# A change to a kernel

A Trainium2 kernel in Tile. Each change is traced through the code before it is run; then its result is given, and at the end why.

## The inputs

From the reference program:

~~~python
D_MODEL = 1024
BATCH = 1
SEQ = 1024
DEPTH = 1
CHUNK = 64
HEAD_DIM = 64
M_HEADS = 4
R_HEADS = 6
W_HEADS = 6
M_WIDTH = M_HEADS * HEAD_DIM
R_WIDTH = R_HEADS * HEAD_DIM
W_WIDTH = W_HEADS * HEAD_DIM
MIX_WIDTH = M_WIDTH + R_WIDTH + W_WIDTH
CONV_WIDTH = 4
W_LORA = 64
A_LORA = 64
G_LORA = 128
D_FF = -(-8 * D_MODEL // (3 * 256)) * 256
M_COLS = 4 * M_WIDTH + 2 * M_HEADS
R_COLS = 4 * R_WIDTH
W_COLS = 3 * W_WIDTH + W_LORA + A_LORA + G_LORA
P_COLS = M_COLS + R_COLS + W_COLS
RMS_EPS = 1e-6
HEAD_LN_EPS = 1e-5
RWKV_LN_EPS = 64e-5
ROPE_BASE = 10000.0
M_INIT = -1e30
kernel_name = "hybrid_mlstm_retention_rwkv7_trunk"
_first_inputs = setup_inputs
_narrow_inputs = setup_inputs
~~~

The reference program's inputs, by name, type and shape:

~~~text
x: float32 [1, 1024, 1024]
w_in: float32 [1, 1024, 3976]
ln1_g: float32 [1, 1024]
ln2_g: float32 [1, 1024]
lnf_g: float32 [1024]
m_conv: float32 [1, 4, 512]
m_b_i: float32 [1, 4]
m_b_f: float32 [1, 4]
m_ln_g: float32 [1, 256]
rw_mu: float32 [1, 1408]
rw_w0: float32 [1, 384]
rw_w_up: float32 [1, 64, 384]
rw_a0: float32 [1, 384]
rw_a_up: float32 [1, 64, 384]
rw_g_up: float32 [1, 128, 384]
rw_k_k: float32 [1, 384]
rw_k_a: float32 [1, 384]
rw_r_k: float32 [1, 384]
rw_ln_g: float32 [1, 384]
rw_ln_b: float32 [1, 384]
w_out: float32 [1, 1024, 1024]
w_gate: float32 [1, 1024, 2816]
w_up: float32 [1, 1024, 2816]
w_down: float32 [1, 2816, 1024]
~~~

## The kernel

This version passes the check below. Parts that the changes do not touch are left out, as marked.

~~~python
import math
from contextlib import ExitStack, nullcontext
from itertools import chain
import numpy as np
import concourse.bass as bass
import concourse.tile as tile
from concourse import mybir
from concourse._compat import with_exitstack
F32 = mybir.dt.float32
F32R = mybir.dt.float32r
AF = mybir.ActivationFunctionType
ALU = mybir.AluOpType
# ... lines 13 to 15 left out
P = 128
T = 1024
D = 1024
HF = 512
KT = 8
DH = 64
NC64 = 16
D_FF = 2816
FT = D_FF // P
# ... lines 25 to 38 left out
for _name, _w in (
    ("ident", 128), ("bones", 128), ("ind", 2), ("mask_k", 64), ("mask_r", 64), ("reset", 128), ("causal", 128), ("center", 128),
# ... lines 41 to 46 left out
def trunk_kernel(ctx: ExitStack, tc: tile.TileContext, a: dict, out: bass.AP):
    nc = tc.nc
    V, S, G, PE, SY = nc.vector, nc.scalar, nc.gpsimd, nc.tensor, nc.sync
    const = ctx.enter_context(tc.tile_pool(name="const", bufs=1))
# ... lines 51 to 53 left out
    wp = ctx.enter_context(tc.tile_pool(name="wp", bufs=1))
    ev = ctx.enter_context(tc.tile_pool(name="ev", bufs=4))
    ps_a = ctx.enter_context(tc.tile_pool(name="ps_a", bufs=3, space=PSUM))
# ... lines 57 to 59 left out
        return ps_a.tile([P, HF], F32, name="acc", tag="acc")
    def misc_tile():
        return ps_m.tile([P, HF], F32, name="misc", tag="misc")
# ... lines 63 to 69 left out
    def cc(name):
        lo, hi = CST[name]
        return cst[:, lo:hi]
    def split_hi(hi, src, scale=1.0):
        S.activation(hi, src, AF.Copy, scale=scale)
# ... lines 75 to 77 left out
        return wp.tile([P, 528], dtype, name=name, tag=name, bufs=bufs)[:, 0:k * n].rearrange("p (k c) -> p k c", k=k)
    def w_part(src):
        raw = w_tile(*src.shape[1:], "wraw", F32, WRAW)
# ... lines 81 to 83 left out
        hi, lo = (w_tile(*raw.shape[1:], n, F32R, WHL) for n in ("whi", "wlo"))
# ... lines 85 to 90 left out
        return split_parts([w_part(src[:, k:k + 4]) for k in (0, 4)], eng)
    def three(ps, w, xh, xl, ks=range(KT)):
        for k in ks:
            hi, lo = w[k]
            PE.matmul(ps, lhsT=hi, rhs=xh[:, k, :], start=(k == 0), stop=False)
            PE.matmul(ps, lhsT=hi, rhs=xl[:, k, :], start=False, stop=False)
            dense[0] = PE.matmul(ps, lhsT=lo, rhs=xh[:, k, :], start=False, stop=(k == KT - 1)).ins
    clock, events = [10.0], {}
# ... lines 99 to 104 stand in the diff
        live = [[0.0, None, g] for g in gens + sharing]
        holder = None
        while live:
            ready = [math.inf if (holder and s is not holder and s[2] in sharing) else
                     max(s[0], events.get(s[1], math.inf)) if s[1] else s[0] for s in live]
            clock[0] = max(clock[0], min(ready))
            s = next(s for s, r in zip(live, ready) if r <= clock[0])
            with nullcontext() if s[2] in sharing or dense[0] is None else tc.issue_after(dense[0]):
                got = next(s[2], None)
            if s is holder:
                holder = None
            if got is None:
                live.remove(s)
            elif isinstance(got, str):
# ... lines 119 to 126 left out
    def rms_stats(pool, acc, ntt, tag, dst):
        ps = misc_tile()
        for t in range(ntt):
            for j, s in enumerate(acc):
# ... lines 131 to 134 left out
    def rms_expand(ps, rstd, t0, n):
        for t in range(n):
            PE.matmul(ps[:, t * P:(t + 1) * P], lhsT=rstd[:, t0 + t:t0 + t + 1].broadcast_to([P, P]),
                      rhs=ident, start=True, stop=True)
    two = (0, 1)
    ym_dram = [dram.tile([HF, 256], F32, name=f"ym_dram{h}", tag=f"ym_dram{h}") for h in two]
    yw_dram = [dram.tile([2, P, HF], F32, name=f"yw_dram{h}", tag=f"yw_dram{h}") for h in two]
    gate_dram = [dram.tile([6, P, HF], F32, name=f"gate_dram{h}", tag=f"gate_dram{h}") for h in two]
    add_dram = [dram.tile([3, P, HF], F32, name=f"add_dram{h}", tag=f"add_dram{h}") for h in two]
    mqk_dram = [dram.tile([4, P, HF], F32, name=f"mqk_dram{h}", tag=f"mqk_dram{h}") for h in two]
    v_dram = [dram.tile([HF, 2048], F32, name=f"v_dram{h}", tag=f"v_dram{h}") for h in two]
# ... lines 146 to 150 left out
    def rows_of(q):
        return slice(q * 64, (q + 1) * 64)
    big = ctx.enter_context(tc.tile_pool(name="big", bufs=2))
    ph1 = ctx.enter_context(ExitStack())
    sb = ph1.enter_context(tc.tile_pool(name="sb", bufs=1, reuse_waits="tile"))
    at = ph1.enter_context(tc.tile_pool(name="at", bufs=1, reuse_waits="tile"))
    NT = 9
    LAT, CHAIN, INV, ATT, NORM, MIX = (1.2, 1.6), 3.4, 28.0, 4.0, 4.0, 1.6
    def tmp(shape=None, name="t"):
        t = sb.tile([P, 520], F32, name=name, tag="t", bufs=NT)
        if shape is None:
            return t[:, 0:HF]
        n = int(np.prod(shape[1:]))
        v = t[:shape[0], 0:n]
        if len(shape) == 3:
            v = v.rearrange("p (a b) -> p a b", b=shape[2])
        return v
# ... lines 168 to 199 left out
    hw0 = const.tile([P, 3], F32, name="hw0")
# ... lines 201 to 208 left out
        S.activation(hi, xt, AF.Copy, scale=vc("ln1_g", k))
# ... lines 210 to 212 left out
        xt, acc = raw[h][:, k, :], sums[h][k % 2]
# ... lines 214 to 235 left out
        S.copy(out=RS[:, h * HF:(h + 1) * HF], in_=ps)
# ... lines 237 to 252 left out
    def proj(*tiles, ws=None, between=iter(())):
        ws = ws or [load_w(a["w_cm"][idx], V) for idx, _ in tiles]
        for h in range(2):
            for (idx, done), w in zip(tiles, ws):
# ... lines 257 to 263 left out
                yield (PART, 0.0, True) if h == 0 or w is not ws[-1] else (PART, 0.0)
# ... lines 265 to 268 left out
    carries = sb.tile([P, 11], F32, name="carry", tag="carry")
    def shift_mix(idx, alloc_p, alloc_m, done):
        carry = carries[:, idx:idx + 1]
        def mix(h, ps):
# ... lines 273 to 281 left out
            S.activation(m, p[:, 1:HF + 1], AF.Copy, scale=omu[:, idx:idx + 1])
# ... lines 283 to 286 left out
    def take_wa(h, m):
        S.activation(m[0:64, :], m[0:64, :], AF.Tanh)
        wa.append(m)
    rkv = {}
    def rwkv_proj():
        rp = lambda: tmp((P, HF + 1), "rp")
        tiles = [shift_mix(0, rp, lambda: sb.tile([P, HF], F32, name="wa", tag="wa", bufs=2), take_wa)]
        for i in range(3):
            if i:
                yield f"taken{i - 1}"
            for n, j in (("r", 2), ("k", 5), ("v", 8)):
                def take(h, m, n=n, i=i):
                    rkv[n, i, h] = m
                    if n == "v":
                        signal(f"rkv{i}{h}", 1.5)
                tiles.append(shift_mix(j + i, rp, tmp, take))
            if i == 0:
                yield from proj(*tiles[:3], ws=first, between=x_steps())
                tiles = tiles[3:]
            for tile_ in tiles:
                yield from proj(tile_)
# ... lines 308 to 310 left out
    def rwkv_prep():
        for i in range(3):
            for h in range(2):
                yield f"rkv{i}{h}"
                if i:
                    yield f"chain{i - 1}{h}"
                yield from rwkv_half(i, h, *(rkv[n, i, h] for n in "rkv"))
    def rwkv_half(i, h, r, k, v):
        ch = slice(i * P, (i + 1) * P)
        pa = misc_tile()
        PE.matmul(pa, lhsT=up[64:128, ch], rhs=wa[h][64:128, :], start=True, stop=True)
        pw = misc_tile()
# ... lines 323 to 328 stand in the diff
        S.activation(t1, kk, AF.Square)
        pn = misc_tile()
        for t in range(4):
            PE.matmul(pn[:, 2 * t:2 * t + 2], lhsT=t1[:, t * P:(t + 1) * P], rhs=cc("ind"), start=True, stop=True)
        rn = sb.tile([P, 8], F32, name="rn", tag="rn")
        V.tensor_scalar(rn, pn[:, 0:8], 1e-24, None, ALU.max)
        G.tensor_tensor(rn, rn, neghalf[:, 0:8], ALU.pow)
        yield 2.6, 4.0
        S.activation(t1, th, AF.Identity, scale=hka[:, i:i + 1], bias=oka[:, i:i + 1])
        V.tensor_tensor(k, k, t1, ALU.mult)
        V.scalar_tensor_tensor(t1, in0=r, scalar=vc("r_k", i), in1=k, op0=ALU.mult, op1=ALU.mult)
        pb = misc_tile()
        PE.matmul(pb, lhsT=cc("bones"), rhs=t1, start=True, stop=True)
        V.tensor_tensor(t1, pb, v, ALU.mult)
        S.activation(t1, t1, AF.Identity, bias=vc("ln_b", i))
        SY.dma_start(out=add_dram[h][i], in_=t1)
        X = sb.tile([P, 8, 2, 64], F32, name="X", tag="X", bufs=2)
        pt = misc_tile()
        for t in range(4):
            PE.matmul(pt[:, t * P:(t + 1) * P], lhsT=v[:, t * P:(t + 1) * P], rhs=cc("center"), start=True, stop=True)
        p4 = pt.rearrange("p (t q d) -> p t q d", t=4, q=2)
        S.copy(out=X[64:128, 1::2, 0, :], in_=p4[64:128, :, 0, :])
# ... lines 351 to 358 stand in the diff
        er = tmp((P, 8, 65), "er")
        G.memset(er[:, :, 0:1], 1.0)
        S.activation(er[:, :, 1:65], c3(cs), AF.Exp, scale=-EDEC)
        ek = cs
        S.activation(ek, cs, AF.Exp, scale=EDEC)
        if h:
            signal(f"taken{i}", 3.0)
        yield 2.0, 6.0
        pe = misc_tile()
        for t in range(4):
            for q in range(2):
                PE.matmul(pe[rows_of(q), t * P:(t + 1) * P],
                          lhsT=rn[:, 2 * t + q:2 * t + q + 1].broadcast_to([P, 64]), rhs=ident,
# ... lines 372 to 375 left out
        E = big.tile([P, 8, 2, 256], F32, name="E", tag="E")
        kb = sb.tile([P, 8, 2, 64], F32, name="kb", tag="kb")
        for q in range(2):
            rows = rows_of(q)
            V.tensor_tensor(kb[rows, :, q, :], c3(th)[rows], c3(ek)[rows], ALU.mult)
            V.tensor_tensor(kb[rows, :, 1 - q, :], c3(k)[rows], c3(ek)[rows], ALU.mult)
            V.tensor_tensor(E[rows, :, q, 128:192], c3(kk)[rows], er[rows, :, 0:64], ALU.mult)
            G.tensor_tensor(E[rows, :, q, 192:256], c3(r)[rows], er[rows, :, 1:65], ALU.mult)
# ... lines 384 to 394 stand in the diff
                msk = cc("mask_k").unsqueeze(1).broadcast_to([P, 4, 64])
                V.tensor_tensor(E[orow, cs4, q, 192:256], g4[rows, :, 0:64], msk[rows], ALU.mult)
                V.tensor_tensor(E[orow, cs4, q, 128:192], g4[orow, :, 0:64], msk[orow], ALU.mult)
                V.tensor_tensor(E[:, cs4, q, 64:128], g4[:, :, 64:128],
                                cc("mask_r").unsqueeze(1).broadcast_to([P, 4, 64]), ALU.mult)
        dl = sb.tile([P, 8], F32, name="dl", tag="dl", bufs=3)
        G.tensor_copy(dl, er[:, :, 64])
        inv = rwkv_inverse_issue(i, h, E)
        hv_E[i, h] = E, inv
        signal(f"ab{i}{h}", 3.0)
        yield 2.2, 4.0
        V.tensor_tensor(kb, kb, er[:, :, 64:65].unsqueeze(3).broadcast_to([P, 8, 2, 64]), ALU.mult)
        for c0 in range(0, 8, 4):
            pt = misc_tile()
            for c in range(4):
                PE.transpose(out=pt[:, c * P:(c + 1) * P], in_=kb[:, c0 + c, :, :].rearrange("p a t -> p (a t)"),
                             identity=ident)
            S.copy(out=E[:, c0:c0 + 4, :, 0:64], in_=pt.rearrange("p (c q d) -> p c q d", c=4, q=2))
        hv[i, h] = dict(E=E, X=X, dl=dl)
        signal(f"prep{i}{h}", 1.0)
        yield 1.0, 1.0
    blk = lambda q, b: slice((1 - q) * 64 + b * 32, (1 - q) * 64 + b * 32 + 32)
    col = lambda b: slice(192 + b * 32, 224 + b * 32)
    lane = lambda g: slice(32 * g, 32 * g + 32)
    def rwkv_inverse_issue(i, h, E):
        ab_d = dram.tile([2, 2, 8, 32, 32], F32, name="ab_d", tag=f"ab_d{i}{h}")
        for q in range(2):
            for b in range(2):
                SY.dma_start(out=ab_d[b, q].rearrange("c s t -> s c t"), in_=E[blk(q, b), :, q, col(b)])
        return ab_d
    def rwkv_inverse():
        for i in range(3):
            for h in range(2):
                yield f"ab{i}{h}"
                E, ab_d = hv_E[i, h]
                MN = sb.tile([P, 32, 32], F32, name="MN", tag="MN")
                R = sb.tile([P, 8, 32], F32, name="R", tag="R")
                SY.dma_start(out=MN, in_=ab_d.rearrange("b q c s t -> (b q c) (s t)").unsqueeze(0).broadcast_to([4, 32, 1024]))
# ... lines 433 to 436 left out
                with late(V):
                    V.tensor_tensor(tv, mf[:, 34:34 + 15 * 66:66].unsqueeze(2).broadcast_to([P, 15, 32]), MN[:, 2:31:2], ALU.mult)
                V.tensor_tensor(MN[:, 1:30:2], MN[:, 1:30:2], tv, ALU.add)
                for u in range(1, 31, 2):
                    n, w = (u + 4) // 4, 31 - u
                    tv = sb.tile([P, 256], F32, name="rt", tag="tq", bufs=2)[:, 0:2 * n * w].rearrange("p (s j t) -> p s j t", j=2, t=w)
                    V.tensor_tensor(tv, R[:, 0:n, u:u + 2].unsqueeze(3).broadcast_to([P, n, 2, w]),
                                    MN[:, u:u + 2, u + 1:32].unsqueeze(1).broadcast_to([P, n, 2, w]), ALU.mult)
# ... lines 445 to 449 left out
                for g in range(4):
                    G.memset(rf[lane(g), g::36], 1.0)
                SY.dma_start(out=r_d.rearrange("b q c (j g) t -> g (b q c) j t", g=4), in_=R)
                T11, Q = (sb.tile([P, 8, 32], F32, name="tq", tag="tq", bufs=2) for _ in two)
                for q in range(2):
                    for b in range(2):
                        SY.dma_start(out=E[blk(q, b), :, q, col(b)], in_=r_d[b, q].rearrange("c s t -> s c t"))
                yield 0.0, 9.0
# ... lines 458 to 463 stand in the diff
                    for q in range(2):
                        PE.matmul(q3[blk(q, 1), c, :], lhsT=E[blk(q, 0), c, q, col(1)], rhs=T11[blk(q, 0), c, :],
                                  start=True, stop=True)
                for q in range(2):
                    S.copy(out=Q[blk(q, 1)], in_=q3[blk(q, 1)])
                for c in range(8):
                    for q in range(2):
                        PE.matmul(r3[blk(q, 0), c, :], lhsT=Q[blk(q, 1), c, :], rhs=E[blk(q, 1), c, q, col(1)],
                                  start=True, stop=True)
                for q in range(2):
                    S.copy(out=E[blk(q, 0), :, q, col(1)], in_=r3[blk(q, 0)])
                signal(f"inv{i}{h}", 2.5)
                yield 1.7, 3.0
    def rwkv_chain():
        for i in range(3):
            yield from rwkv_chain_pair(i)
    def rwkv_chain_pair(i):
        st = None
        for h in range(2):
            yield f"inv{i}{h}"
            yield f"prep{i}{h}"
            E, X, dl = (hv[i, h][n] for n in ("E", "X", "dl"))
            for c in range(8):
                if c == 7 and h == 0:
                    yield f"prep{i}1"
                if c % 4 == 0:
                    if len(yws) > 1:
                        yield f"out{len(yws) - 2}"
                    yw = sb.tile([P, 4, 64], F32, name="yw", tag="yw", bufs=2)
                    var = sb.tile([P, 4], F32, name="yvar", tag="yvar", bufs=2)
                first, last = h == 0 and c == 0, h == 1 and c == 7
                if first:
                    st = sb.tile([P, 64], F32, name="st", tag="st", bufs=2)
                    G.memset(st, 0.0)
                    for q in range(2):
                        G.memset(X[rows_of(q), 0, q, :], 0.0)
                chn = chain_tile()
                pm = sb.tile([P, 64], F32, name="pm", tag="pm", bufs=2)
                for q in range(2):
                    PE.matmul(chn[rows_of(1 - q), 0:64], lhsT=E[:, c, q, 128:192], rhs=X[:, c, q, :],
                              start=True, stop=True, skip_group_check=True)
                S.copy(out=pm, in_=chn[:, 0:64])
                yield 0.4, LAT[0]
                for q in range(2):
                    PE.matmul(chn[rows_of(q), 64:128], lhsT=E[rows_of(1 - q), c, q, 192:256], rhs=pm[rows_of(1 - q), :],
                              start=False, stop=True, skip_group_check=True)
                for q in range(2):
                    d, o = rows_of(q), rows_of(1 - q)
                    PE.matmul(chn[o, 192:256], lhsT=E[d, c, q, 192:256], rhs=st[d, :], start=False, stop=False,
                              skip_group_check=True)
# ... lines 514 to 516 left out
                for q in range(2):
                    if not last:
                        PE.matmul(chn[rows_of(q), 128:192], lhsT=E[:, c, q, 0:64], rhs=X[:, c, q, :], start=False, stop=True,
                                  skip_group_check=True)
                for q in range(2):
                    PE.matmul(chn[rows_of(1 - q), 192:256], lhsT=E[:, c, q, 64:128], rhs=X[:, c, q, :], start=False, stop=True,
                              skip_group_check=True)
                if not last:
                    nX, n = (X, c + 1) if c < 7 else (hv[i, 1]["X"], 0)
                    nst = sb.tile([P, 64], F32, name="st", tag="st", bufs=2)
# ... lines 527 to 551 left out
                    gate = lambda: sb.tile([P, 256], F32, name="gate", tag="gate", bufs=2)
# ... lines 553 to 578 left out
    def rwkv_gate():
        gup = a_tile("gup")
        SY.dma_start(out=gup, in_=a["g_up"])
        def take(h, s):
            S.activation(s, s, AF.Tanh, scale=0.5)
            V.tensor_scalar(s, s, 0.5, 0.5, ALU.mult, ALU.add)
            for i in range(3):
                pg = misc_tile()
                PE.matmul(pg, lhsT=gup[:, i * P:(i + 1) * P], rhs=s, start=True, stop=True)
                for w in range(2):
                    g = etmp(name="g")
                    S.activation(g, pg, AF.Copy, scale=1.0 if w else vc("ln_g", i))
                    SY.dma_start(out=gate_dram[h][3 * w + i], in_=g)
# ... lines 592 to 616 left out
    def tok_proj(g, ts=range(KT)):
# ... lines 618 to 630 left out
        for t in ts:
# ... lines 632 to 635 left out
                rot = at.tile([P, P], F32, name="rot", tag="rot", bufs=2)
# ... lines 637 to 647 left out
            elif g in (2, 3, 4):
                v4, o4 = (z.rearrange("p (h x d) -> p h x d", x=2, d=32) for z in (vt, o))
                cs = rot.rearrange("p (w x d) -> p w x d", w=2, x=2)
# ... lines 651 to 673 left out
    def a_tile(name, n=384, parts=P):
        return at.tile([P, 384], F32, name=name, tag="a", bufs=11)[0:parts, 0:n]
    def mlstm_gates():
# ... lines 677 to 684 left out
        V.scalar_tensor_tensor(t0, in0=gf, scalar=-1.0, in1=gf, op0=ALU.mult, op1=ALU.min)
        S.activation(t0, t0, AF.Exp)
        S.activation(t0, t0, AF.Ln, bias=1.0)
        V.scalar_tensor_tensor(t0, in0=gf, scalar=0.0, in1=t0, op0=ALU.min, op1=ALU.subtract)
        V.tensor_tensor_scan(gf, data0=ones, data1=t0, initial=0.0, op0=ALU.mult, op1=ALU.add)
        V.tensor_tensor(gg, gi, gf, ALU.subtract)
        V.tensor_tensor_scan(t1, data0=ones, data1=gg, initial=M_INIT, op0=ALU.mult, op1=ALU.max)
# ... lines 692 to 712 left out
        S.activation(gf, gf, AF.Exp, scale=-1.0)
        S.activation(gi, t1, AF.Exp, scale=-1.0, bias=mpl)
        S.activation(t0, gg, AF.Exp, bias=ng)
        V.tensor_scalar(t0, t0, 0.125, None, ALU.mult)
        dec = at.tile([32, 1], F32, name="dec", tag="dec")
        S.activation(dec, mpl, AF.Exp, bias=ng)
        d_d = dram.tile([32], F32, name="d_d", tag="d_d")
        SY.dma_start(out=d_d.unsqueeze(1), in_=dec)
        decr = at.tile([P, 8, 2], F32, name="decr", tag="decr")
        dfull = at.tile([P, 32], F32, name="dfull", tag="dfull")
        SY.dma_start(out=dfull, in_=d_d.unsqueeze(0).broadcast_to([P, 32]))
        dv = dfull.rearrange("r (c p q) -> r q c p", q=2, p=2)
        for q in range(2):
            S.copy(out=decr[rows_of(q)], in_=dv[rows_of(q), q])
        tok = at.tile([P, 4, 8, 4], F32, name="gtok", tag="gtok")
        pt = misc_tile()
        for w, z in enumerate((gg, gf, gi, t0)):
            PE.transpose(out=pt[:, w * 32:(w + 1) * 32], in_=z, identity=ident[0:32, 0:32])
        S.copy(out=tok, in_=pt[:, 0:P].rearrange("p (w c h) -> p w c h", w=4, c=8))
        mg.update(g_d=g_d, decr=decr, gs=tok[:, 0], emr=tok[:, 1], iw=tok[:, 2], sw=tok[:, 3])
    CS, RR = {}, {}
    def head_norm(y, n, eps, sq, gate):
        S.activation(sq, y, AF.Square)
        var = sb.tile([P, 8], F32, name="var", tag="var", bufs=2)[:, 0:n]
# ... lines 737 to 739 left out
    def norm_factor(y, var, n, eps):
        V.tensor_scalar(var, var, 1.0 / 64, eps, ALU.mult, ALU.add)
        G.tensor_tensor(var, var, neghalf[:, 0:n], ALU.pow)
        G.tensor_tensor(y, y, var.unsqueeze(2).broadcast_to([P, n, 64]), ALU.mult)
    def chunk_of(c):
        return c // 4, slice((c % 4) * P, (c % 4) * P + P)
    def mlstm_load(c):
        h2, sl = chunk_of(c)
        qT, kT = (a_tile("mq", 256).rearrange("p (k t) -> p k t", k=2) for _ in two)
        for z, k0 in ((qT, 0), (kT, 2)):
            SY.dma_start(out=z, in_=mqk_dram[h2][k0:k0 + 2, :, sl].rearrange("k p t -> p k t"))
        MV = a_tile("MV", 260).rearrange("p (h d) -> p h d", h=4)
# ... lines 752 to 754 left out
        for q in range(2):
            w = a_tile("w", 256).rearrange("p (h t) -> p h t", h=2)
            SY.dma_start(out=w, in_=mg["g_d"][4 * c + q:4 * c + 4:2, :].unsqueeze(0).broadcast_to([P, 2, P]))
            ws.append(w)
        return qT, kT, MV, ws
    def mlstm_weights(c, ws):
        for q, w in enumerate(ws):
            G.tensor_tensor(w, w, cc("causal").unsqueeze(1).broadcast_to([P, 2, P]), ALU.add)
    def mlstm_exps(c, ws):
        for q, w in enumerate(ws):
            for p in range(2):
                hd = 2 * p + q
                S.activation(w[:, p, :], w[:, p, :], AF.Exp, scale=-1.0, bias=mg["gs"][:, c, hd:hd + 1])
    def mlstm_chunk(c, qT, kT, MV, ws):
        h2, sl = chunk_of(c)
        og = a_tile("og", 256)
        SY.dma_start(out=og, in_=v_dram[h2][sl, 256:512])
        hh = a_tile("hh", 260).rearrange("p (h d) -> p h d", h=4)
        scores = [misc_tile() for _ in two]
        for p in range(2):
            for q, pss in enumerate(scores):
# ... lines 776 to 789 stand in the diff
            if c:
                V.tensor_tensor(dst, p4[:, 1], mg["iw"][:, c, q::2].unsqueeze(2).broadcast_to([P, 2, 65]), ALU.mult)
                V.tensor_tensor(dst, dst, p4[:, 0], ALU.add)
            else:
                V.tensor_copy(dst, p4[:, 0])
        if c < KT - 1:
            pk = misc_tile()
            for p in range(2):
                PE.transpose(out=pk[:, p * P:(p + 1) * P], in_=kT[:, p, :], identity=ident)
            ks = a_tile("mks", 256).rearrange("p (h d) -> p h d", d=64)
            V.tensor_tensor(ks, pk[:, 0:256].rearrange("p (h d) -> p h d", d=64),
                            mg["sw"][:, c, :].unsqueeze(2).broadcast_to([P, 4, 64]), ALU.mult)
            pc = misc_tile()
            p3 = pc[:, 0:130].rearrange("p (a e) -> p a e", a=2)
            for p in range(2):
                for q in range(2):
                    PE.matmul(p3[rows_of(q), p, :], lhsT=ks[:, 2 * p + q, :], rhs=MV[:, 2 * p + q, :], start=True, stop=True)
            nw = at.tile([P, 2, 65], F32, name="CS", tag="CS", bufs=2)
            if c == 0:
                S.copy(out=nw, in_=p3)
            else:
                for p in range(2):
                    V.scalar_tensor_tensor(nw[:, p, :], in0=CS["t"][:, p, :], scalar=mg["decr"][:, c, p:p + 1],
                                           in1=p3[:, p, :], op0=ALU.mult, op1=ALU.add)
            CS["t"] = nw
        return hh, og
    def mlstm_finish(c, hh, og):
# ... lines 817 to 819 left out
        V.scalar_tensor_tensor(dn, in0=hh[:, :, 64], scalar=-1.0, in1=hh[:, :, 64], op0=ALU.mult, op1=ALU.max)
        V.tensor_tensor(dn, dn, mg["emr"][:, c, :], ALU.max)
        V.reciprocal(dn, dn)
        V.tensor_tensor(y, y, dn.unsqueeze(2).broadcast_to([P, 4, 64]), ALU.mult)
        head_norm(y, 4, 1e-5, a_tile("ysq", 256).rearrange("p (h d) -> p h d", d=64), og.rearrange("p (h d) -> p h d", d=64))
        SY.dma_start(out=ym_dram[h2][sl].rearrange("p (h d) -> p h d", d=64), in_=y)
    def ret_load(c):
        h2, sl = chunk_of(c)
        tiles = []
        for w in range(3):
            z = a_tile("rqkv"[0] + "qkv"[w])
            SY.dma_start(out=z, in_=v_dram[h2][sl, 512 + 384 * w:896 + 384 * w])
            tiles.append(z)
        return tiles
    def ret_chunk(c, qt, kt, RV):
        h2, sl = chunk_of(c)
        qkT = []
        for z in (qt, kt):
            pk = misc_tile()
            for p in range(3):
                PE.transpose(out=pk[:, p * P:(p + 1) * P], in_=z[:, p * P:(p + 1) * P], identity=ident)
            zT = a_tile("rT").rearrange("p (k t) -> p k t", k=3)
            S.copy(out=zT, in_=pk[:, 0:384].rearrange("p (k t) -> p k t", k=3))
            qkT.append(zT)
        qT, kT = qkT
        y = a_tile("ry").rearrange("p (h d) -> p h d", d=64)
        scores = [misc_tile() for _ in two]
        for p in range(3):
# ... lines 848 to 867 stand in the diff
            pr = misc_tile()
            p3 = pr[:, 0:192].rearrange("p (a e) -> p a e", a=3)
            for p in range(3):
                for q in range(2):
                    hd = slice((2 * p + q) * 64, (2 * p + q) * 64 + 64)
                    PE.matmul(p3[rows_of(q), p, :], lhsT=kt[:, hd], rhs=RV[:, hd], start=True, stop=True)
            nw = at.tile([P, 3, 64], F32, name="RR", tag="RR", bufs=2)
            if c:
                V.tensor_tensor(nw, p3, RR["t"], ALU.add)
                V.tensor_tensor(nw, nw, cc("cdec").unsqueeze(2).broadcast_to([P, 3, 64]), ALU.mult)
            else:
                V.tensor_tensor(nw, p3, cc("cdec").unsqueeze(2).broadcast_to([P, 3, 64]), ALU.mult)
            RR["t"] = nw
        return (y,)
    def ret_finish(c, y):
        h2, sl = chunk_of(c)
        rg = a_tile("rg").rearrange("p (h d) -> p h d", d=64)
        SY.dma_start(out=rg, in_=v_dram[h2][sl, 1664:2048].rearrange("p (h d) -> p h d", d=64))
        head_norm(y, 6, 1e-5, a_tile("ysq").rearrange("p (h d) -> p h d", d=64), rg)
    def ret_store(c, y):
        h2, sl = chunk_of(c)
        yh, yl = yT[h2]
        pt = misc_tile()
        for p in range(3):
            PE.transpose(out=pt[:, p * P:(p + 1) * P], in_=y[:, 2 * p:2 * p + 2, :].rearrange("p h d -> p (h d)"), identity=ident)
        p3 = pt[:, 0:384].rearrange("p (k t) -> p k t", k=3)
        split_hi(yh[:, 2:5, sl], p3)
        split_lo(yl[:, 2:5, sl], p3, yh[:, 2:5, sl])
    yT, x2, sqa2, h2h, h2l = [], [], [], [], []
    x2_dram = [dram.tile([KT, P, HF], F32, name=f"x2_dram{h}", tag=f"x2_dram{h}") for h in two]
    def norms():
        for h in range(2):
            yield f"mlstm{h}"
            yield f"proj{h}"
            yh, yl = yT[h]
            for t in range(0, 4, 2):
                ym = tmp((P, 2, 256), "ym")
                SY.dma_start(out=ym, in_=ym_dram[h][t * P:(t + 2) * P].rearrange("(t p) c -> p t c", p=P))
                yield 0.0, 4.0
                for k in range(2):
                    pt = misc_tile()[:, 0:256]
                    for j in range(2):
                        PE.transpose(out=pt[:, j * P:(j + 1) * P], in_=ym[:, j, k * P:(k + 1) * P], identity=ident)
                    sl = slice(t * P, (t + 2) * P)
                    S.activation(yh[:, k, sl], pt, AF.Copy, scale=vc("m_ln_g", k))
# ... lines 913 to 915 left out
            for i in range(2):
                yield f"out{4 * i + 2 * h + 1}"
                yw = tmp(name="ywt")
# ... lines 919 to 924 left out
            yield f"ret{h}"
            signal(f"normed{h}", 2.0)
    def out_tile(h, d, w, between=iter(()), after=None):
# ... lines 928 to 936 left out
        def rest():
            if d == 0:
                sqa2.append(etmp(name="sqa2"))
# ... lines 940 to 944 left out
            S.activation(x[:, d, :], r, AF.Copy, scale=vc("ln2_g", d))
        if after is None:
            rest()
        else:
            after.append(rest)
    def load_residual(h):
        x2.append(big.tile([P, KT, HF], F32, name=f"x2_{h}", tag="E"))
        for d in range(KT):
            SY.dma_start(out=x2[h][:, d, :], in_=a["xT"][:, d, h * HF:(h + 1) * HF])
    def out_proj():
        yield "normed0"
        load_residual(0)
        for d in range(KT):
            w = load_w(a["w_out"][d])
            for n, _ in enumerate(out_tile(0, d, w)):
# ... lines 960 to 963 left out
    def second_norm(h, after=1):
        for _ in range(after):
# ... lines 966 to 968 left out
        for _ in range(4):
            yield
        pr = misc_tile()
        rms_expand(pr, rs, 0, 4)
        S.copy(out=RS[:, h * HF:(h + 1) * HF], in_=pr)
    def fillers():
        yield from rwkv_gate()
        yield from tok_proj(0)
        for j in range(4):
            yield from mlstm_proj(j)
        gates = mlstm_gates()
        next(gates)
        for n, got in enumerate(tok_proj(1)):
# ... lines 982 to 985 left out
        for g in range(2, 5):
            yield from tok_proj(g)
        for h in range(2):
            for g in range(5, 8):
                yield from tok_proj(g, range(4 * h, 4 * h + 4))
                if g == 6:
                    signal(f"qkv_r{h}", 5.0)
            yT.append([act.tile([P, KT, HF], F32R, name="act", tag="act") for _ in two])
            signal(f"proj{h}", 5.0)
    def attention():
        def weigh(t, args):
            if len(args) == 4:
                with late(G):
                    mlstm_weights(t, args[-1])
        def exps(t, args):
# ... lines 1001 to 1008 stand in the diff
            yield start
            args, before = load(ts.start), None
            yield 0.0, 6.0
            weigh(ts.start, args)
# ... lines 1013 to 1019 stand in the diff
                if t < ts.stop - 1:
                    weigh(t + 1, args)
                if store and before:
                    yield f"proj{t // 4}"
                    store(t - 1, *before)
                    yield 0.4, 0.0
                finish(t, *y)
                yield 0.0, NORM
                if t < ts.stop - 1:
                    exps(t + 1, args)
# ... lines 1030 to 1040 left out
    with ExitStack() as ph3:
        sb = ph3.enter_context(tc.tile_pool(name="sb3", bufs=1, reuse_waits="tile"))
# ... lines 1043 to 1069 left out
        def product(ps, n, w, start, stop, between=iter(())):
            hi_x, lo_x = op[n]
            for k in range(4):
                hi, lo = w[k]
                PE.matmul(ps, lhsT=hi, rhs=hi_x[:, k, :], start=(start and k == 0), stop=False, skip_group_check=True)
                PE.matmul(ps, lhsT=hi, rhs=lo_x[:, k, :], start=False, stop=False, skip_group_check=True)
                PE.matmul(ps, lhsT=lo, rhs=hi_x[:, k, :], start=False, stop=(stop and k == 3), skip_group_check=True)
# ... lines 1077 to 1193 left out
        def take(h, g, parts=None):
            gs = GROUPS[g]
            act_tile = lambda: act.tile([P, KT, HF], F32R, name="act", tag="act")
            if parts is None or parts.start == 0:
                ah[h, "t", g] = [new() for new in ((act_tile, act_tile), (act2_tile, act2_tile), (act2_tile, act_tile))[g]]
            hi, lo = ah[h, "t", g]
            for f in range(gs.start, gs.stop, 4)[parts or slice(None)]:
                here = [y for y in range(f, min(f + 4, gs.stop)) if h == 0 and y in DIRECT]
                n = min(4, gs.stop - f) - len(here)
                if n:
                    if (h, f) not in fetched:
                        fetch(h, f, n)
                    r = fetched.pop((h, f))
                parts = [(f + z, 2, r[:, z:z + 2, :]) for z in range(0, n, 2)] + [(y, 1, direct[y].unsqueeze(1)) for y in here]
                for y, m, src in parts:
                    o = slice(y - gs.start, y - gs.start + m)
                    split_hi(hi[:, o, :], src)
                    split_lo(lo[:, o, :], src, hi[:, o, :])
                    for z in range(m):
                        ah[h, y + z] = hi[:, o.start + z, :], lo[:, o.start + z, :]
        x3 = {}
        def final(h, sl, sqa):
            n = sl.stop - sl.start
            yield
            rs = sb.tile([P, 4], F32, name="rsc", tag="rsc", bufs=2)
            rms_stats(sb, sqa, n // P, "c", rs)
            yield
            pr = misc_tile()
# ... lines 1222 to 1230 left out
        def down(h, d, sl):
            box = {}
            def mult(f0, w):
# ... lines 1234 to 1237 left out
                for z, (hi, lo) in enumerate(w):
# ... lines 1239 to 1242 left out
                    PE.matmul(ps, lhsT=lo, rhs=hi_a[:, sl], start=False, stop=(f == FT - 1))
                    if z % 2:
                        next(ends[0], None)
                if h == 0 and d == KT - 1 and f0 + 4 in (8, 16, 24):
                    take(1, f0 // 8)
                if f0 + 4 < FT:
# ... lines 1249 to 1253 left out
                if d == 0:
                    sqa3[h] = sb.tile([P, HF], F32, name="sqa3", tag="pre", bufs=2 * NPRE)
                sqa = sqa3[h][:, sl]
                sq = etmp(sl.stop - sl.start, "sq3") if d else sqa
                S.activation(sq, x, AF.Square)
                if 0 < d < KT - 1:
                    V.tensor_tensor(sqa, sqa, sq, ALU.add)
                if d == KT - 1:
                    for _ in ends[0]:
# ... lines 1263 to 1269 stand in the diff
        hi0, lo0 = (act.tile([P, KT, HF], F32R, name="act", tag="act") for _ in two)
        t15, t15l, t6 = (act2_tile() for _ in range(3))
        op.update({1: (hi0[:, 0:4], lo0[:, 0:4]), 2: (hi0[:, 4:8], lo0[:, 4:8]), 5: (t15[:, 0:4], t15l[:, 0:4]),
                   3: (t15[:, 4:8], t15l[:, 4:8]), 6: (t6[:, 0:4], t6[:, 4:8])})
        w = load_w(a["w_out"][0])
        between = chain(second_norm(0, 4), first_half())
        held = []
        for d in range(KT):
            ahead = load_w(a["w_out"][d + 1]) if d < KT - 1 else None
            for _ in out_tile(1, d, w, between, held if d == KT - 1 else None):
                pass
            w = ahead
            if d in two:
# ... lines 1283 to 1288 left out
        t7, t4 = (act.tile([P, KT, HF], F32R, name="act", tag="act") for _ in two)
# ... lines 1290 to 1296 left out
        for j in range(NPRE):
            ws = [load_w(raw[2 * j]) for raw in raws]
            ps = []
            for m in two:
                ps.append(acc_tile())
                product(ps[m], 1, ws[m][0:4], True, True, steps)
                pre[j, m] = sb.tile([P, HF], F32, name="pre", tag="pre", bufs=2 * NPRE)
                copy = S.copy(out=pre[j, m], in_=ps[m])
                if j == m == 0:
                    with tc.issue_after(copy.ins):
# ... lines 1307 to 1309 left out
            for m in two:
# ... lines 1311 to 1317 left out
        items = [item for pair, _ in pairs for item in pair]
        last = len(items)
        every = slice(0, HF)
        for h in two:
            for d in range(KT):
                parts = [every] if h == 0 or d < KT - 1 else [slice(0, 256), slice(256, HF)]
                for sl in parts:
                    items += down(h, d, sl)
        ready = []
        for i in range(len(items) + AHEAD):
            if i < len(items):
                ready.append(items[i][0]())
            i -= AHEAD
            if i < 0:
                continue
            items[i][1](ready[i])
# ... lines 1334 to 1343 stand in the diff
        for _ in ends[0]:
            pass
def _constants():
    f = np.float32
    c = np.zeros((P, NCST), f)
    def put(name, val):
        lo, hi = CST[name]
        c[:, lo:hi] = np.asarray(val, f).reshape(P, hi - lo)
# ... lines 1352 to 1358 left out
    put("reset", np.broadcast_to((np.arange(128) % 64 != 0)[None, :], (P, P)))
    put("center", np.eye(P) - ((p[:, None] // 64) == (p[None, :] // 64)) / 64.0)
    put("causal", np.where(p[:, None] <= p[None, :], 0.0, 1e30))
# ... lines 1362 to 1368 left out
    rot = np.concatenate([cos, cos, -sin, sin], axis=1).reshape(KT, P, P).transpose(1, 0, 2)
    return c, np.ascontiguousarray(rot, f)
def _layout(inp):
    g = {k: np.asarray(v) for k, v in inp.items()}
# ... lines 1373 to 1389 left out
    for n in ("w_gate", "w_up"):
        ar[n] = np.ascontiguousarray(g[n][0].reshape(KT, P, FT, P).transpose(2, 1, 0, 3))
    ar["w_down"] = np.ascontiguousarray(g["w_down"][0].reshape(FT, P, KT, P).transpose(2, 1, 0, 3))
# ... lines 1393 to 1425 left out
~~~

## The check

Each version is built for the chip and then run in the instruction-level simulator with its race detector on. The run must end, and the outputs must be finite and agree with the reference within bounds. A version can fail by a data race, a semaphore race, a deadlock, NaN or inf, wrong values, a read of memory that it has not written, or a refusal by the build. The simulator fills memory that was never written with NaN and refuses most reads of bytes that still belong to an earlier tile. Tile gives a tile its slot at its first write; tiles of one tag take their slots in the order in which the code first writes them, while other ready work may be reordered; a deadlock over slots is found when the kernel is built.

## Change 1, to the kernel above

~~~diff
--- before.py
+++ after.py
@@ -99,6 +99,12 @@
     def late(eng):
         return tc.issue_after(next(i for i in reversed(nc.cur_bb.bb.instructions) if i.engine == eng.engine))
     dense = [None]
+    def alternate(*rows):
+        prev = None
+        for pair in zip(*rows):
+            with nullcontext() if prev is None else tc.issue_after(prev):
+                for mm in pair:
+                    prev = mm().ins
     def signal(name, after=0.0):
         events[name] = clock[0] + after
     def weave(gens, sharing):
@@ -323,6 +329,8 @@
         PE.matmul(pw, lhsT=up[0:64, ch], rhs=wa[h][0:64, :], start=True, stop=True)
         th = tmp(name="th")
         S.activation(th, pa, AF.Tanh, scale=0.5, bias=ha0[:, i:i + 1])
+        cs = tmp(name="cs")
+        S.activation(cs, pw, AF.Tanh, scale=0.5, bias=hw0[:, i:i + 1])
         kk = tmp(name="kk")
         S.activation(kk, k, AF.Copy, scale=vc("k_k", i))
         t1 = tmp(name="t1")
@@ -351,8 +359,6 @@
         S.copy(out=X[0:64, 0::2, 1, :], in_=p4[0:64, :, 1, :])
         S.copy(out=X[64:128, 0::2, 0, :], in_=p4[0:64, :, 0, :])
         S.copy(out=X[0:64, 1::2, 1, :], in_=p4[64:128, :, 1, :])
-        cs = tmp(name="cs")
-        S.activation(cs, pw, AF.Tanh, scale=0.5, bias=hw0[:, i:i + 1])
         V.tensor_scalar(cs, cs, 0.5, 0.5, ALU.mult, ALU.add)
         for z in (slice(z, z + P) for z in range(0, HF, P)):
             V.tensor_tensor_scan(cs[:, z], data0=cc("reset"), data1=cs[:, z], initial=0.0, op0=ALU.mult, op1=ALU.add)
@@ -384,11 +390,9 @@
         yield 1.2, 7.0
         for c0 in range(0, 8, 4):
             grams = [misc_tile().rearrange("p (c x) -> p c x", c=4) for _ in two]
-            for c in range(4):
-                for q, g4 in enumerate(grams):
-                    rows = rows_of(q)
-                    PE.matmul(g4[:, c, :], lhsT=kb[rows, c0 + c, :, :].rearrange("p a t -> p (a t)"),
-                              rhs=E[rows, c0 + c, q, 128:256], start=True, stop=True)
+            gram = lambda q, c: PE.matmul(grams[q][:, c, :], lhsT=kb[rows_of(q), c0 + c, :, :].rearrange("p a t -> p (a t)"),
+                                          rhs=E[rows_of(q), c0 + c, q, 128:256], start=True, stop=True)
+            alternate(*([lambda q=q, c=c: gram(q, c) for c in range(4)] for q in two))
             for q, g4 in enumerate(grams):
                 rows, orow = rows_of(q), rows_of(1 - q)
                 cs4 = slice(c0, c0 + 4)
@@ -458,6 +462,7 @@
                 for q in range(2):
                     with late(V):
                         V.transpose(out=T11[blk(q, 0)], in_=E[blk(q, 0), :, q, col(0)])
+                yield 0.0, 1.5
                 pqr = misc_tile()
                 q3, r3 = (pqr[:, z:z + 256].rearrange("p (c t) -> p c t", c=8) for z in (0, 256))
                 for c in range(8):
@@ -776,14 +781,15 @@
                 rows = rows_of(q)
                 PE.matmul(pss[:, p * P:(p + 1) * P], lhsT=kT[rows, p, :], rhs=qT[rows, p, :], start=True, stop=True)
         for q, pss in enumerate(scores):
-            rows = rows_of(q)
             V.scalar_tensor_tensor(ws[q], in0=pss[:, 0:256].rearrange("p (a b) -> p a b", a=2), scalar=0.125, in1=ws[q],
                                    op0=ALU.mult, op1=ALU.mult)
-            po = misc_tile()
-            p4 = po[:, 0:260].rearrange("p (w a e) -> p w a e", w=2, a=2)
-            if c:
-                for p in range(2):
-                    PE.matmul(p4[:, 1, p, :], lhsT=qT[rows, p, :], rhs=CS["t"][rows, p, :], start=True, stop=True)
+        yield 0.6, 1.4
+        p4s = [misc_tile()[:, 0:260].rearrange("p (w a e) -> p w a e", w=2, a=2) for _ in two]
+        if c:
+            carried = lambda q, p: PE.matmul(p4s[q][:, 1, p, :], lhsT=qT[rows_of(q), p, :], rhs=CS["t"][rows_of(q), p, :],
+                                             start=True, stop=True)
+            alternate(*([lambda q=q, p=p: carried(q, p) for p in range(2)] for q in two))
+        for q, p4 in enumerate(p4s):
             for p in range(2):
                 PE.matmul(p4[:, 0, p, :], lhsT=ws[q][:, p, :], rhs=MV[:, 2 * p + q, :], start=True, stop=True)
             dst = hh[:, q::2, :]
@@ -848,20 +854,21 @@
             for q, pss in enumerate(scores):
                 rows = rows_of(q)
                 PE.matmul(pss[:, p * P:(p + 1) * P], lhsT=kT[rows, p, :], rhs=qT[rows, p, :], start=True, stop=True)
-        for q, pss in enumerate(scores):
-            rows = rows_of(q)
-            sw = a_tile("rsw").rearrange("p (a t) -> p a t", a=3)
-            V.scalar_tensor_tensor(sw, in0=cc("causal").unsqueeze(1).broadcast_to([P, 3, P]), scalar=1.0,
+        sws = []
+        for pss in scores:
+            sws.append(a_tile("rsw").rearrange("p (a t) -> p a t", a=3))
+            V.scalar_tensor_tensor(sws[-1], in0=cc("causal").unsqueeze(1).broadcast_to([P, 3, P]), scalar=1.0,
                                    in1=pss[:, 0:384].rearrange("p (a j) -> p a j", a=3), op0=ALU.is_lt, op1=ALU.mult)
-            po = misc_tile()
-            p3 = po[:, 0:192].rearrange("p (a e) -> p a e", a=3)
-            if c:
-                for p in range(3):
-                    PE.matmul(p3[:, p, :], lhsT=qT[rows, p, :], rhs=RR["t"][rows, p, :], start=(p == 0), stop=False,
-                              skip_group_check=True)
+        yield 1.4, 1.4
+        p3s = [misc_tile()[:, 0:192].rearrange("p (a e) -> p a e", a=3) for _ in two]
+        if c:
+            carried = lambda q, p: PE.matmul(p3s[q][:, p, :], lhsT=qT[rows_of(q), p, :], rhs=RR["t"][rows_of(q), p, :],
+                                             start=(p == 0), stop=False, skip_group_check=True)
+            alternate(*([lambda q=q, p=p: carried(q, p) for p in range(3)] for q in two))
+        for q, p3 in enumerate(p3s):
             for p in range(3):
                 hd = 2 * p + q
-                PE.matmul(p3[:, p, :], lhsT=sw[:, p, :], rhs=RV[:, hd * 64:hd * 64 + 64], start=(c == 0), stop=True,
+                PE.matmul(p3[:, p, :], lhsT=sws[q][:, p, :], rhs=RV[:, hd * 64:hd * 64 + 64], start=(c == 0), stop=True,
                           skip_group_check=True)
             V.tensor_tensor(y[:, q::2, :], p3, cc("qdec")[:, q::2].unsqueeze(2).broadcast_to([P, 3, 64]), ALU.mult)
         if c < KT - 1:
@@ -1001,8 +1008,8 @@
             if len(args) == 4:
                 with late(S):
                     mlstm_exps(t, args[-1])
-        mlstm = ("mlstm", 4.2, mlstm_load, mlstm_chunk, mlstm_finish, None)
-        ret = ("ret", 5.0, ret_load, ret_chunk, ret_finish, ret_store)
+        mlstm = ("mlstm", 3.0, mlstm_load, mlstm_chunk, mlstm_finish, None)
+        ret = ("ret", 3.6, ret_load, ret_chunk, ret_finish, ret_store)
         for (name, cost, load, chunk, finish, store), start, ts in (
             (mlstm, "qkv_m", range(KT)), (ret, "qkv_r0", range(4)), (ret, "qkv_r1", range(4, KT)),
         ):
@@ -1013,7 +1020,7 @@
             yield 0.0, 2.0
             exps(ts.start, args)
             for t in ts:
-                y = chunk(t, *args)
+                y = yield from chunk(t, *args)
                 if t < ts.stop - 1:
                     args = load(t + 1)
                 yield cost, ATT
@@ -1263,7 +1270,7 @@
                         pass
                     ends[0] = final(h, sl, [sqa, sq])
             return [(lambda f=f: w_split(w_part(a["w_down"][d][:, f:min(f + 4, FT)])), lambda w, f=f: mult(f, w))
-                    for f in range(0, FT, 4)]
+                    for f in ((0, 4, 8, 16, 12, 20) if (h, d) == (0, 0) else range(0, FT, 4))]
         ends = [iter(())]
         pairs = [wino(j, m) for j in range(FT // 2) for m in two]
         load_residual(1)
@@ -1334,10 +1341,9 @@
             ready[i] = None
             if i == last - 9:
                 fetch(0, 0)
-            if i in (last - 5, last - 4):
-                take(0, i - last + 5)
-            elif i in (last - 1, last + 1):
-                take(0, 2, slice((i - last + 1) // 2, (i - last + 1) // 2 + 1))
+            for n, (g, z) in {last - 5: (0, 0), last - 4: (1, 0), last - 1: (2, 0), last: (1, 1), last + 1: (2, 1)}.items():
+                if i == n:
+                    take(0, g, slice(z, z + 1) if g else None)
             if i == last - 1:
                 for h in two:
                     x3[h] = big.tile([P, KT, HF], F32, name="x3", tag="E")
~~~

### Trace

1. The hunks in order.
 - `alternate(*rows)`: new helper that issues matmuls pairwise under `tc.issue_after`.
 - `rwkv_half`: `cs = tmp(name="cs")` and its Tanh of `pw` move up, ahead of `kk` and `t1`. This touches pool `sb`, tag "t", `bufs=NT`, and one misc bank.
 - Grams: the same matmuls, through `alternate`, on two misc banks.
 - `rwkv_inverse`: a new `yield 0.0, 1.5` before `pqr`.
 - `mlstm_chunk`: a new yield, two `p4s` banks together, carried matmuls alternated.
 - `ret_chunk`: two `rsw` tiles (tag "a", 11 slots), a yield, two `p3s` banks.
 - `attention`: costs change, and `yield from chunk`.
 - `down`: the order of f for (h, d) == (0, 0) becomes 0, 4, 8, 16, 12, 20.
 - Tail loop: the `take` calls are re-timed, with group 1 in two parts.

2. `alternate`. For grams, `rows` is two lists of four closures with `q=q, c=c` bound; `zip` gives (q0,c0),(q1,c0), and so on. `prev = mm().ins` uses the same attribute as `dense[0] = PE.matmul(...).ins`. Each later pair gets an edge from an already traced PE instruction, so the edges point backward only. `gram` reads `grams` and `c0` at call time, and the calls happen in the same trip. No cycle arises here.

3. Grams and row tiles. q=0 contracts partitions 0-63 into `grams[0]`; q=1 contracts 64-127 into `grams[1]`. The Trainium skill's PSUM page says two row tiles may not write one bank at the same time. Here each row tile has its own misc tile of [P, 512] fp32, one full bank. Closed by `grams = [misc_tile()... for _ in two]`.

4. The moved `cs`: how many tag "t" slots are live? `NT = 9`, and `tmp` gives `tag="t", bufs=NT`. The users that count here are the shift buffers `rp`, the mixed tiles `m` (through `shift_mix(j + i, rp, tmp, take)`, stored in `rkv[n, i, h]`), and inside `rwkv_half` `th`, `kk`, `t1`, `cs`, `er`. For one i, `rkv` holds r, k, v for h=0 and h=1: six slots when all are projected.

5. The old order at half (i, 0) with six held: `th` 7, `kk` 8, `t1` 9. `t1` is released after `SY.dma_start(out=add_dram[h][i], in_=t1)`. `v` is last read by the `center` matmuls. Then `cs` takes a free slot: r, k, `th`, `kk`, `cs` and the three of h=1 are 8, and `er` is the ninth. The old code fits nine exactly.

6. The new order at the same point: `th` 7, `cs` 8, `kk` 9, then `S.activation(t1, kk, AF.Square)` is the first write of `t1` and needs a tenth slot. Can any of the nine be released before `t1` exists?
 - `v` (h=0): read by `V.tensor_tensor(t1, pb, v, ALU.mult)`, which needs `t1`.
 - `k`: `V.tensor_tensor(k, k, t1, ALU.mult)` needs `t1`, and later `kb` reads `k`.
 - `r`: read by the `r_k` product into `t1`, then into E.
 - `th`: read into `t1` by the Identity activation, then by `kb`.
 - `kk`: read into E[..., 128:192] together with `er`, and `er` takes its "t" slot after `t1`.
 - `cs`: becomes `ek`, read in `kb` products; those multiply by `th` and `k`, and their accesses are traced after `t1`, `k` in particular waiting on `t1`. Its release depends on all its accessors, including `V.tensor_tensor(kb[rows, :, 1 - q, :], c3(k)[rows], c3(ek)[rows], ...)`, hence on `t1`.
 - r, k, v of h=1: read only in `rwkv_half(i, 1)`, whose own `th` is a later "t" tile and so is placed after `t1`.
 Nothing can release a slot, so the tenth tile waits for ever if the six are really held.

7. Are all six first-written before `t1` of half (i, 0)? For i = 0 not necessarily. `take` signals `rkv00` when v of h=0 is done, with 1.5 us added. v of h=1 is another 24 matmuls of N=512, near 5 us at the TensorE page's isolated 216 ns gap. `t1` may then be traced with five held: 5 + `th`, `cs`, `kk`, `t1` = 9, and the next `rp` waits for `t1`'s release. The first pair may get by.

8. For i = 1, `rwkv_proj` resumes on `taken0`, signalled in half (0, 1) after `ek`. `rwkv_prep` must get both `rkv10` and `yield f"chain{i - 1}{h}"`, that is `chain00`. Where `chain00` is signalled is in left-out lines; by its name it follows the chain over half 0 of pair 0. That chain waits for `inv00` and `prep00`. The inverse's yields include `INV` = 28.0 and those of each of the eight chunks `CHAIN` = 3.4, about 27: at least near 55 us after `ab00`. The six half projections of pair 1 need near 31 us and start once half (0, 1) has passed `ek`, which waits for no chain. So v of h=1 is very likely traced before half (1, 0). Pair 2 repeats the pattern.

9. Check against other space: `wa` tiles have their own tag "wa". `rp` is free once `m` is made. `norms` takes further "t" tiles only later. Nothing lowers six plus four, and no hunk changes `NT`. The suspicion stands: on tag "t" the count is 10 against 9.

10. Yield in `rwkv_inverse`. `T11` is written before it and read after; tag "tq" is seen only in that generator, so no foreign tile enters between `T11` and `Q`. Closed by `tag="tq", bufs=2`.

11. `mlstm_chunk`. Both scores are read by V before the new yield; `p4s` then take two misc banks. For c > 0 the first writes come in order q0, q1; for c = 0 they come in the second loop, again q0, q1. The misc count is in a left-out line, but `scores` already holds two at once and both are released by reads traced earlier. CS["t"] is still the old state, because `nw` is assigned later.

12. `ret_chunk`. Carried p = 0 has start=True and clears the bank's bits, then p = 1, 2 with start False. The edges keep pairs in order, and the later `rsw` products add where the bits are set. With c = 0 each has start=True on disjoint columns with one matmul per group: nothing is lost. Tag "a": qt, kt, RV, two rT, two rsw and the previous y are 8; `y` makes 9 of 11.

13. `yield from chunk` returns `(hh, og)` and `(y,)`; `finish(t, *y)` fits both. Both chunks contain a yield on every path.

14. `down` and the takes. Item last+3 is f0 = 16 and needs group 2, part 0, taken at last-1. f0 = 12 at last+4 needs (1,1), taken at last; f0 = 20 at last+5 needs (2,1), taken at last+1. The first f is 0 and the last is 20, so start and `stop=(f == FT - 1)` stay at the ends. `take(0, 1, slice(0, 1))` creates the tiles and slice(1, 2) reuses them.

15. Weighing. Every hunk but one closes. The early `cs` raises peak demand of tag "t" from 9 to 10 with nine slots, and each holder's release depends on `t1`. The one uncertainty is the projection timing against `chain00`, which favours all six being held. The forecast is a slot deadlock, found when the kernel is built.

Verdict before the run: it deadlocks (chance of passing: 22 in 100).

### Result

The version deadlocked.

~~~text
DeadlockException: Deadlock detected!
Tile t1_2396 (needed by I-2397, InstActivation from kernel.py::337) is waiting for a slot of tag 't' of pool 'sb' (bufs=9); all of that tag's slots are held by cs_2392, kk_2394, t_1296, t_1352, t_1396, t_1477, t_1543, t_1648, th_2390.
Tile gate_2431 (needed by I-2433, InstDMACopy from kernel.py::559) is waiting for a slot of tag 'gate' (without tag= or offset=, a tile's tag is its name) of pool 'sb' (bufs=2); all of that tag's slots are held by gate_1962, gate_1966.
Tile whi_3337 (needed by I-3339, InstActivation from kernel.py::74) is waiting for a slot of tag 'whi' (without tag= or offset=, a tile's tag is its name) of pool 'wp' (bufs=4); all of that tag's slots are held by whi_2760, whi_2764, whi_2768, whi_2772.
Tile wraw_3335 (needed by I-3336, InstDMACopy from kernel.py::81) is waiting for a slot of tag 'wraw' (without tag= or offset=, a tile's tag is its name) of pool 'wp' (bufs=3); all of that tag's slots are held by wraw_3329, wraw_3331, wraw_3333.
Tile rot_3174 (needed by I-3175, InstDMACopy from kernel.py::642) is waiting for a slot of tag 'rot' (without tag= or offset=, a tile's tag is its name) of pool 'at' (bufs=2); all of that tag's slots are held by rot_2941, rot_3071.
Tile yw_2908 (needed by I-3040, InstTensorCopy from kernel.py::537) is waiting for a slot of tag 'yw' (without tag= or offset=, a tile's tag is its name) of pool 'sb' (bufs=2); all of that tag's slots are held by yw_1873, yw_2357.
Tile acc_3207 (needed by I-3210, InstMatmult from kernel.py::644) is waiting for a slot of tag 'acc' (without tag= or offset=, a tile's tag is its name) of pool 'ps_a' (bufs=3); all of that tag's slots are held by acc_2940, acc_3070, acc_3173.
If the tiles on a line above must be live at the same time, raise bufs= for their tag or give some of them another tag.
  line 1428, in kernel: with tile.TileContext(nc) as tc:
~~~

## Trying a fix

Step 6 found it: `t1_2396` is the tenth tile for nine slots of tag 't', held by `th_2390`, `cs_2392`, `kk_2394` and six `t_` tiles. The repair takes `cs` only after `t1`'s last use, yet still before `pt` needs a bank.

~~~diff
--- before.py
+++ after.py
@@ -330,6 +330,4 @@
         th = tmp(name="th")
         S.activation(th, pa, AF.Tanh, scale=0.5, bias=ha0[:, i:i + 1])
-        cs = tmp(name="cs")
-        S.activation(cs, pw, AF.Tanh, scale=0.5, bias=hw0[:, i:i + 1])
         kk = tmp(name="kk")
         S.activation(kk, k, AF.Copy, scale=vc("k_k", i))
@@ -351,4 +349,6 @@
         S.activation(t1, t1, AF.Identity, bias=vc("ln_b", i))
         SY.dma_start(out=add_dram[h][i], in_=t1)
+        cs = tmp(name="cs")
+        S.activation(cs, pw, AF.Tanh, scale=0.5, bias=hw0[:, i:i + 1])
         X = sb.tile([P, 8, 2, 64], F32, name="X", tag="X", bufs=2)
         pt = misc_tile()
~~~

Six held tiles plus `th`, `kk` and `t1` make nine. `cs` can take the slot of `t1` once its store ends, and `er` that of `v` after the `center` matmuls. The bank of `pw` is again held over a yield, with two attention banks beside it at most, as before the change. The other lines of the message are likely consequences of the first, but a fault hidden behind the build remains possible. Chance of passing: 84 in 100.

The patched version passed the check.

The run confirms that build and simulation end cleanly with `cs` taken after the store from `t1`; the patched version was not run on a chip. The patch cures the fault for the check, because `cs` now waits only for holders that can leave. It gives up the early read of `pw`, whose bank stays held across `yield 2.6, 4.0`. Giving `cs` a tag of its own would keep that read, if SBUF has the space. No run tested the other hunks alone.

## Why change 1 failed

The rule is in the code, where `NT = 9` slots serve one shared tag, and in the check's terms: a tile takes its slot at its first write, in code order, so a full tag needs a holder that can be released without the waiting tile. Before the change, the first write of `cs` stood behind the last uses of `t1` and `v`, which left room for `cs` and then `er`.

On a chip. The build stops while the instructions are being ordered, so no program exists and nothing reaches a chip.

The trace in hindsight. The forecast was right. Steps 4 to 6 decided it, and they hold. Step 8 rested on left-out lines for where `chain00` is signalled, and on reading `CHAIN` and `INV` as time costs. The result settles its doubt whether six tiles can be held at once. It does not print which `i` the waiting half belongs to. Step 14 leaned on group bounds that are not printed. The other hunks are unchanged in the patched version, which passed the check as a whole.

To carry over. When a tile's first write is moved ahead of other tiles of the same tag, recount the slots live at each later first write, including long-lived tiles held for another stage, and check that some holder can be released without the waiting tile.
